# A change to a kernel

A Trainium2 kernel in Tile. Each change is traced through the code before it is run; then its result is given, and at the end why.

## The reference

~~~python
import math
import jax, jax.numpy as jnp
from jax import lax
import numpy as np
D_MODEL = 2048
BATCH = 1
SEQ = 512
DEPTH = 2
D_FOURIER = D_MODEL // 2
FOURIER_GROUPS = 8
FOURIER_GROUP_DIM = D_FOURIER // FOURIER_GROUPS
V_HEAD_DIM = 128
D_ATTN = D_MODEL // 2
N_HEADS = D_ATTN // V_HEAD_DIM
QK_NOPE_DIM = 128
QK_ROPE_DIM = 64
QK_HEAD_DIM = QK_NOPE_DIM + QK_ROPE_DIM
Q_LORA_RANK = D_MODEL // 4
KV_LORA_RANK = D_MODEL // 8
D_MIX = D_FOURIER + D_ATTN
IN_SPLITS = (D_FOURIER, D_FOURIER, Q_LORA_RANK, KV_LORA_RANK, QK_ROPE_DIM, D_ATTN)
D_IN = sum(IN_SPLITS)
ROPE_THETA = 10000.0
Q_BLOCK = 128
NORM_EPS = 1e-6
DEEPNORM_ALPHA = (2 * DEPTH) ** 0.25
DEEPNORM_BETA = (8 * DEPTH) ** -0.25
kernel_name = "hybrid_fnet_mla_deepnorm_adaln"
def _layernorm(x, g=None, b=None):
    xf = x.astype(jnp.float32)
    mu = jnp.mean(xf, axis=-1, keepdims=True)
    var = jnp.mean(jnp.square(xf - mu), axis=-1, keepdims=True)
    y = (xf - mu) * lax.rsqrt(var + NORM_EPS)
    if g is not None:
        y = y * g.astype(jnp.float32) + b.astype(jnp.float32)
    return y.astype(x.dtype)
def _rmsnorm(x, g):
    xf = x.astype(jnp.float32)
    y = xf * lax.rsqrt(jnp.mean(jnp.square(xf), axis=-1, keepdims=True) + NORM_EPS)
    return (y * g.astype(jnp.float32)).astype(x.dtype)
def _rope_tables(positions, dtype):
    inv_freq = ROPE_THETA ** (-jnp.arange(0, QK_ROPE_DIM, 2, dtype=jnp.float32) / QK_ROPE_DIM)
    ang = positions.astype(jnp.float32)[..., None] * inv_freq
    return jnp.cos(ang).astype(dtype), jnp.sin(ang).astype(dtype)
def _apply_rope(x, cos, sin):
    x1, x2 = jnp.split(x, 2, axis=-1)
    return jnp.concatenate([x1 * cos - x2 * sin, x2 * cos + x1 * sin], axis=-1)
def _fourier_mix(u, w_fmix):
    B, S, _ = u.shape
    ug = u.reshape(B, S, FOURIER_GROUPS, FOURIER_GROUP_DIM).astype(jnp.float32)
    f = jnp.real(jnp.fft.fftn(ug, axes=(1, 3), norm="ortho")).astype(u.dtype)
    y = jnp.einsum("bsgc,gcd->bsgd", f, w_fmix)
    return y.reshape(B, S, D_FOURIER)
def _mla_attention(q_nope, q_rope, k_nope, k_rope, v):
    B, S, H, _ = q_nope.shape
    nb = S // Q_BLOCK
    scale = 1.0 / math.sqrt(QK_HEAD_DIM)
    qn = q_nope.reshape(B, nb, Q_BLOCK, H, QK_NOPE_DIM).transpose(1, 0, 2, 3, 4)
    qr = q_rope.reshape(B, nb, Q_BLOCK, H, QK_ROPE_DIM).transpose(1, 0, 2, 3, 4)
    def block(args):
        qn_b, qr_b = args
        s = (jnp.einsum("bqhd,bkhd->bhqk", qn_b, k_nope)
             + jnp.einsum("bqhr,bkr->bhqk", qr_b, k_rope)).astype(jnp.float32) * scale
        p = jax.nn.softmax(s, axis=-1).astype(v.dtype)
        return jnp.einsum("bhqk,bkhd->bqhd", p, v)
    o = lax.map(block, (qn, qr))
    return o.transpose(1, 0, 2, 3, 4).reshape(B, S, H * V_HEAD_DIM)
def setup_inputs(seed: int = 0) -> dict:
    key = jax.random.key(seed)
    ks = jax.random.split(key, 16)
    f32 = jnp.float32
    x = jax.random.normal(ks[0], (BATCH, SEQ, D_MODEL), f32)
    c = jax.random.normal(ks[1], (BATCH, D_MODEL), f32)
    offs = jax.random.randint(ks[2], (BATCH, 1), 0, SEQ, dtype=jnp.int32)
    positions = (jnp.arange(SEQ, dtype=jnp.int32)[None, :] + offs).astype(jnp.int32)
    w_ada = jax.random.normal(ks[3], (DEPTH, D_MODEL, 3 * D_MODEL), f32) * D_MODEL ** -0.5
    b_ada = 0.02 * jax.random.normal(ks[4], (DEPTH, 3 * D_MODEL), f32)
    w_in = jax.random.normal(ks[5], (DEPTH, D_MODEL, D_IN), f32) * D_MODEL ** -0.5
    q_norm = 1.0 + 0.02 * jax.random.normal(ks[6], (DEPTH, Q_LORA_RANK), f32)
    w_q_b = jax.random.normal(ks[7], (DEPTH, Q_LORA_RANK, N_HEADS * QK_HEAD_DIM), f32) * Q_LORA_RANK ** -0.5
    kv_norm = 1.0 + 0.02 * jax.random.normal(ks[8], (DEPTH, KV_LORA_RANK), f32)
    w_kv_b = jax.random.normal(ks[9], (DEPTH, KV_LORA_RANK, N_HEADS * (QK_NOPE_DIM + V_HEAD_DIM)), f32) * KV_LORA_RANK ** -0.5
    w_fmix = jax.random.normal(ks[10], (DEPTH, FOURIER_GROUPS, FOURIER_GROUP_DIM, FOURIER_GROUP_DIM), f32) * FOURIER_GROUP_DIM ** -0.5
    w_out = jax.random.normal(ks[11], (DEPTH, D_MIX, D_MODEL), f32) * (D_MIX ** -0.5 * DEEPNORM_BETA)
    ln_g = 1.0 + 0.02 * jax.random.normal(ks[12], (DEPTH, D_MODEL), f32)
    ln_b = 0.02 * jax.random.normal(ks[13], (DEPTH, D_MODEL), f32)
    return {"x": x, "c": c, "positions": positions, "w_ada": w_ada, "b_ada": b_ada,
            "w_in": w_in, "q_norm": q_norm, "w_q_b": w_q_b, "kv_norm": kv_norm,
            "w_kv_b": w_kv_b, "w_fmix": w_fmix, "w_out": w_out, "ln_g": ln_g, "ln_b": ln_b}
def reference(x, c, positions, w_ada, b_ada, w_in, q_norm, w_q_b, kv_norm, w_kv_b,
              w_fmix, w_out, ln_g, ln_b):
    B, S, D = x.shape
    cos, sin = _rope_tables(positions, x.dtype)
    cos_q, sin_q = cos[:, :, None, :], sin[:, :, None, :]
    c_act = jax.nn.silu(c)
    split_pts = list(np.cumsum(IN_SPLITS)[:-1])
    for l in range(DEPTH):
        mod = c_act @ w_ada[l] + b_ada[l]
        shift, scale, gate = jnp.split(mod, 3, axis=-1)
        h = _layernorm(x) * (1.0 + scale[:, None, :]) + shift[:, None, :]
        p = h @ w_in[l]
        u_f, z_f, cq, ckv, k_r, z_a = jnp.split(p, split_pts, axis=-1)
        y_f = _fourier_mix(u_f, w_fmix[l]) * jax.nn.silu(z_f)
        q = (_rmsnorm(cq, q_norm[l]) @ w_q_b[l]).reshape(B, S, N_HEADS, QK_HEAD_DIM)
        q_nope, q_rope = q[..., :QK_NOPE_DIM], _apply_rope(q[..., QK_NOPE_DIM:], cos_q, sin_q)
        kv = (_rmsnorm(ckv, kv_norm[l]) @ w_kv_b[l]).reshape(B, S, N_HEADS, QK_NOPE_DIM + V_HEAD_DIM)
        k_nope, v = kv[..., :QK_NOPE_DIM], kv[..., QK_NOPE_DIM:]
        k_rope = _apply_rope(k_r, cos, sin)
        y_a = _mla_attention(q_nope, q_rope, k_nope, k_rope, v) * jax.nn.silu(z_a)
        y = jnp.concatenate([y_f, y_a], axis=-1) @ w_out[l]
        x = _layernorm(DEEPNORM_ALPHA * x + gate[:, None, :] * y, ln_g[l], ln_b[l])
    return x
_drawn_inputs = setup_inputs
def setup_inputs(seed=0):
    import zlib
    import numpy as np
    out = dict(_drawn_inputs(seed))
    spreads = {}
    factors = {'b_ada': 7.037, 'q_norm': 8.0, 'w_q_b': 4.681, 'kv_norm': 8.0}
    for name, (base, spread) in spreads.items():
        noise = np.random.default_rng([zlib.crc32(name.encode()), seed]).standard_normal(out[name].shape)
        drawn = base * np.exp(spread * noise) if base else spread * noise
        out[name] = __import__('jax').numpy.asarray(drawn.astype(out[name].dtype))
    for name, factor in factors.items():
        out[name] = (out[name] * factor).astype(out[name].dtype)
    return out
~~~

## The kernel

This version passes the check below. Parts that the changes do not touch are left out, as marked.

~~~python
import math
from contextlib import ExitStack
import concourse.bass as bass
import concourse.tile as tile
from concourse import mybir
from concourse.masks import make_identity
from concourse._compat import with_exitstack
F32 = mybir.dt.float32
F32R = mybir.dt.float32r
I32 = mybir.dt.int32
AF = mybir.ActivationFunctionType
ALU = mybir.AluOpType
# ... lines 13 to 15 left out
P = 128
S = 512
D = 2048
NT = S // P
NK = D // P
H = 8
G = 8
DEPTH = 2
DIN = 3904
U0, Z0, CQ0, CKV0, ZA0 = 0, 1024, 2048, 2560, 2880
# ... lines 26 to 44 left out
class Stream:
# ... lines 46 to 48 left out
    def ahead(self, raw, conv):
        self.ar, self.ac = raw, conv
    def add(self, u):
        self.units.append(u)
    def next(self):
        self.start(1)
        self.pos += 1
        return self.units[self.pos - 1].out
    def start(self, extra=0):
        i, n = self.pos, len(self.units) if self.limit is None else self.limit
        for j in range(i, min(n, i + extra + self.ac)):
            self.units[j].conv()
        for j in range(i, min(n, i + extra + self.ar)):
            self.units[j].load()
@with_exitstack
def trunk_kernel(ctx: ExitStack, tc: tile.TileContext, x, c, positions, w_ada, b_ada, w_in, q_norm,
                 w_q_b, kv_norm, w_kv_b, w_fmix, w_out, ln_g, ln_b, dft, chan, invf, odds, out):
# ... lines 66 to 77 stand in the diff
    wrp = ctx.enter_context(tc.tile_pool(name="wrp", bufs=3))
    acp = ctx.enter_context(tc.tile_pool(name="acp", bufs=2))
    bp = ctx.enter_context(tc.tile_pool(name="bp", bufs=35))
    adp = ctx.enter_context(tc.tile_pool(name="adp", bufs=6))
    t2p = ctx.enter_context(tc.tile_pool(name="t2p", bufs=9))
    smp = ctx.enter_context(tc.tile_pool(name="smp", bufs=4))
# ... lines 84 to 90 left out
    def big(shape, dt=F32R):
        return bp.tile(shape, dt, tag="b", name=nm("b"))
    def wraw(shape):
        return wrp.tile(shape, F32, tag="wr", name=nm("wr"))
    def t2(shape, dt=F32):
        return t2p.tile(shape, dt, tag="t2", name=nm("t2"))
# ... lines 97 to 100 left out
    def pm():
        return psm.tile([P, 512], F32, tag="pm", name=nm("pm"))
    def f(ap):
        return ap.bitcast(F32)
    def split(hi, lo, src):
        A.copy(hi, src)
        V.tensor_tensor(lo, src, f(hi), op=ALU.subtract)
    def mm3(o, lh, ll, rh, rl, first, last):
        PE.matmul(o, lh, rh, start=first, stop=False)
        PE.matmul(o, lh, rl, start=False, stop=False)
        PE.matmul(o, ll, rh, start=False, stop=last)
# ... lines 112 to 122 left out
    for tb in range(NT):
# ... lines 124 to 131 left out
    odd = const.tile([1, 258], F32R, name="odd")
# ... lines 133 to 139 left out
    def rsqrt_eps(dst, src, n, tag, mul=1.0):
        t = sm(n, tag + "_v")
        V.tensor_scalar(t, src, mul, EPS, op0=ALU.mult, op1=ALU.add)
        GP.tensor_tensor(dst, t, mhalf[:, :n], op=ALU.pow)
    pv = pm()
    PE.transpose(out=pv[:, :108], in_=vec, identity=ident[:108, :108])
# ... lines 146 to 152 left out
    modT = [const.tile([P, 48], F32, name=f"modT{l}") for l in range(DEPTH)]
    def ada_load(l, r, nr, pieces):
# ... lines 155 to 159 left out
        for c0, n in pieces:
            (GP if l == 1 and c0 >= 32 * P else SP).dma_start(t[:, :, o:o + n],
# ... lines 162 to 164 left out
    def ada_finish(l, red, c0, n, parts):
        m, b = (t.rearrange("p (a k) -> p a k", k=16)[:, c0 // 16:c0 // 16 + parts, c0 % 16:c0 % 16 + n]
                for t in (modT[l], vecT[:, 48 * l:48 * l + 48]))
        V.tensor_tensor(m, red.rearrange("p (a k) -> p a k", a=parts), b, op=ALU.add)
    def ada_tiles(l, pieces):
        nr = 1024 // sum(n for _, n in pieces)
        t = []
        for r0 in range(0, NK, nr):
            if r0 == 12:
                st.units[0].load()
            t.append(ada_load(l, r0, nr, pieces))
        return t
    late = []
    def ada(l, pieces, cols, tiles=None):
        w = sum(n for _, n in pieces)
        nr = 1024 // w
        two = 2 if w <= 512 else 1
        acc = acp.tile([P, 1024], F32, tag="acc", name=nm("acc"))[:, :two * w].rearrange("p (a n) -> p a n", a=two)
        for r0 in range(0, NK, nr):
            t = tiles[r0 // nr] if tiles else ada_load(l, r0, nr, pieces)
            for r in range(r0, r0 + nr):
                a = acc[:, r % two]
                if r < two:
                    V.tensor_scalar(a, t[:, r - r0], cact[:, r:r + 1], None, op0=ALU.mult)
                else:
                    V.scalar_tensor_tensor(out=a, in0=t[:, r - r0], scalar=cact[:, r:r + 1], in1=a,
                                           op0=ALU.mult, op1=ALU.add)
            if r0 + nr < NK:
                yield
        def finish():
            red = sm(8, 'red')
            for i in range(0, w // P, 4 // two):
                ps = pm()
                n = min(4 // two, w // P - i)
                for j in range(n):
                    for a in range(two):
                        o = (j * two + a) * P
                        PE.transpose(out=ps[:, o:o + P], in_=acc[:, a, (i + j) * P:(i + j + 1) * P], identity=ident)
                V.tensor_reduce(red[:, i:i + n], ps[:, :n * two * P].rearrange("p (j q) -> p j q", j=n),
                                axis=AX.X, op=ALU.add)
            ada_finish(l, red[:, :w // P], *cols)
            if cols[0] == 40:
                ps = pm()
                PE.transpose(out=ps[0:16, 0:P], in_=modT[l][:, 32:48], identity=ident)
                row = t2([16, P])
                A.copy(row, ps[0:16, 0:P])
                SP.dma_start(gated[l:l + 1, :].rearrange("l (j q) -> (l j) q", q=P), row)
        late.append([DL0 if l == 0 and pieces[0][0] == SZ[0] * P else DLY, finish])
        yield
    def finish_late(steps=None):
        for e in list(late):
            if steps is not None:
                e[0] -= steps
            if steps is None or e[0] <= 0:
                late.remove(e)
                e[1]()
    def pairs(k0, nk):
        return [(k, min(2, k0 + nk - k)) for k in range(k0, k0 + nk, 2)]
    STEPS = [(sum(SZ[:i]), n) for i, n in enumerate(SZ)]
    def first_blocks(k, nk):
        return ([(k * P, nk * P), (D + k * P, nk * P)],
                (k, nk, 2))
    def chunks(nk):
        return [min(4, nk - i) for i in range(0, nk, 4)]
    def background():
        for k0, nk in STEPS[1:]:
# ... lines 231 to 238 left out
    bg = background()
    stop = [False]
    credit = [0.0]
    def bg_step(n):
        finish_late(1)
        credit[0] += n
        while credit[0] >= 0.999:
            credit[0] -= 1.0
            if not stop[0]:
                stop[0] = next(bg, False)
# ... lines 249 to 274 left out
        V.tensor_tensor(nmr, nmean, rstd, op=ALU.mult)
# ... lines 276 to 278 left out
        ps = pm()
        for tb in range(NT):
# ... lines 281 to 283 left out
    def make_h(l, src, k):
        t = t2([P, S])
        A.activation(t, src, AF.Identity, scale=modT[l][:, 16 + k:17 + k], bias=modT[l][:, k:k + 1])
        hk = big([P, 2, S])
        split(hk[:, 0], hk[:, 1], t)
        return hk
    for tb in range(NT):
        normalise(xt[tb])
    def dense(src, row0, col0, n, nr=2):
        def load():
            t = wraw([P, nr, n])
            SP.dma_start(t, src[row0:row0 + nr * P, col0:col0 + n].rearrange("(r p) c -> p r c", p=P))
            return t
        def conv(t):
            h, l = big([P, nr, n]), big([P, nr, n])
            split(h, l, t)
            return h, l
# ... lines 301 to 312 stand in the diff
            V.tensor_tensor(e[:, :, 1:64], c[:, :, 1:64], c[:, :, 127:64:-1], op=ALU.add)
            V.tensor_tensor(w[:, 520:1024].rearrange("p (g c) -> p g c", c=63), c[:, :, 1:64], c[:, :, 127:64:-1],
                            op=ALU.subtract)
            A.copy(e[:, :, 0], c[:, :, 0])
            A.copy(w[:, 512:520], c[:, :, 64])
            split(hi, lo, w)
            r = orow[:, k:k + 1]
            if k == 0:
                xacc[0] = acp.tile([P, 1024], F32, tag="acc", name=nm("xacc"))
                V.tensor_scalar(xacc[0][:, :520], w[:, :520], r, None, op0=ALU.mult)
            else:
                V.scalar_tensor_tensor(out=xacc[0][:, :520], in0=w[:, :520], scalar=r, in1=xacc[0][:, :520],
                                       op0=ALU.mult, op1=ALU.add)
            return hi, lo
        return Unit(load, conv)
# ... lines 328 to 332 left out
        A.activation(hi, src, AF.Copy, scale=g)
        V.scalar_tensor_tensor(out=lo, in0=src, scalar=g, in1=f(hi), op0=ALU.mult, op1=ALU.subtract)
    def wq_unit(l, h0, nh, off, n):
        def load():
            t = wraw([P, 4, nh, n])
            for k in range(4):
                SP.dma_start(t[:, k], w_q_b[l, k * P:(k + 1) * P, :].rearrange(
                    "p (h c) -> p h c", c=192)[:, h0:h0 + nh, off:off + n])
            return t.rearrange("p k h c -> p k (h c)")
        def conv(t):
            s = [big([P, 2, 2, nh * n]) for _ in range(2)]
            for k in range(4):
                scaled(s[k // 2][:, 0, k % 2], s[k // 2][:, 1, k % 2], t[:, k], gcol(l, k))
            return lambda a, k: s[k // 2][:, a, k % 2]
        return Unit(load, conv)
    def wkv_unit(l, h0):
        def load():
            t = wraw([P, 2, 512])
            SP.dma_start(t, w_kv_b[l, :, h0 * 256:h0 * 256 + 512].rearrange("(k p) c -> p k c", p=P))
            return t
        def conv(t):
            s = [big([P, 2, 512]) for _ in range(2)]
            for k in range(2):
                scaled(s[k][:, 0], s[k][:, 1], t[:, k], kcol(l, k))
            return lambda a, k: s[k][:, a].rearrange("p (h s c) -> p h s c", h=2, s=2)
# ... lines 358 to 368 stand in the diff
                st.add(dense(src, k2 * 256, c0, n))
    for l in range(DEPTH):
# ... lines 371 to 380 stand in the diff
                st.add(fold_unit(w_in[l], k))
            add_groups(w_in[l], [ZF[1], CQ, CKV])
            for k2 in range(8):
                if k2 in (0, 4):
                    st.add(wq_unit(l, k2, 4, 128, 64))
                st.add(dense(w_in[l], k2 * 256, *ZA[1]))
        for h0 in range(0, H, 2):
            st.add(wkv_unit(l, h0))
            st.add(wq_unit(l, h0, 2, 0, 128))
        add_groups(w_out[l], [(c0, 512) for c0 in range(0, D, 512)])
        ends.append(len(st.units))
    def tm_half(banks, w, act, k0, n, first, last, tbs=range(NT)):
        wh, wl = w
        nr = wh.shape[1]
        for tb in tbs:
            ts = slice(tb * P, (tb + 1) * P)
            for i in range(nr):
                a = act[k0 + i]
                mm3(banks[tb][:, :n], a[:, 0, ts], a[:, 1, ts], wh[:, i], wl[:, i],
                    first and i == 0, last and i == nr - 1)
    def fm_half(banks, w, act, k0, first, last):
        wh, wl = w
        nr = wh.shape[1]
        for j in range(4):
            js = slice(j * P, (j + 1) * P)
            for i in range(nr):
# ... lines 407 to 436 stand in the diff
        cw, nq, dt = [[None, None], [None, None]], [], []
        cc = big([P, 2, P], F32)
        GP.dma_start(cc, chan.rearrange("a p c -> p a c"))
        wf = big([P, G, P], F32)
        SP.dma_start(wf, w_fmix[l].rearrange("g m d -> m g d"))
        for hf in range(2):
            for a in range(3):
                lhs = big([P, P], F32)
                if a < 2:
                    for d in range(2):
                        V.tensor_copy(lhs[:, d * 64:d * 64 + 64], cc[:, a, 0:64])
                else:
                    V.tensor_copy(lhs, cc[:, 0, 64:65].broadcast_to([P, P]))
                ps = pm()
# ... lines 451 to 482 left out
        V.tensor_scalar(turns, turns, MAGIC, None, op0=ALU.subtract)
# ... lines 484 to 487 left out
        A.activation(cos_t, ang, AF.Sin, scale=0.5)
        V.tensor_tensor(cos_t, cos_t, cos_t, op=ALU.mult)
        V.tensor_scalar(cos_t, cos_t, -2.0, 1.0, op0=ALU.mult, op1=ALU.add)
        return cos_t, sin_t
    xT = []
    def make_xT(k0, k1):
        for k in range(k0, k1, 2):
# ... lines 495 to 498 left out
            for i in range(2):
                A.copy(t[:, i], transposed(xt, k + i))
            xT.append(t)
# ... lines 502 to 504 left out
    st.units[0].conv()
    st.units[1].load()
    make_xT(2, XE)
    for _ in ada(0, pieces0, cols0, tiles0):
        pass
    st.units[1].conv()
    finish_late()
    h = [None] * NK
    for k in range(SZ[0]):
# ... lines 514 to 519 stand in the diff
        for i in range(2):
            for x in range(2):
                o = (i * 2 + x) * P
                PE.transpose(out=ps[:, o:o + P], in_=xh[p + 2 * x][k // 8][:, ((k + i) % 8) * P:][:, :P],
                             identity=ident)
        for i in range(2):
            m = k + i
            A.activation(t[:, i].rearrange("p x t -> p (x t)"), ps[:, i * 256:i * 256 + 256], AF.Identity,
                         scale=modT[1][:, 16 + m:17 + m], bias=modT[1][:, m:m + 1])
        V.tensor_tensor(v[:, :, 0], t[:, :, 0], t[:, :, 1], op=ALU.add)
        V.tensor_tensor(v[:, :, 1], t[:, :, 0], t[:, :, 1], op=ALU.subtract)
        if p == 0:
            A.copy(orow[:, k:k + 2], v[:, :, 1, 0])
# ... lines 533 to 539 left out
    cw = dt = xh = None
    hold = [None]
    early = []
    for l in range(DEPTH):
        sums = {}
        def tm_group(g, work=lambda: None, ada=0):
            banks = [pa() for _ in range(NT)]
# ... lines 547 to 552 left out
        def first_group():
            banks = [pa() for _ in range(4)]
            def part(w, k0, p, last):
                wh, wl = w
                for j in range(4):
                    js = slice(j * P, (j + 1) * P)
# ... lines 559 to 571 left out
            for k2 in range(NE, 8):
                fm_half(banks, st.next(), h, k2 * 2, False, k2 == 7)
            return banks
        def fm_group(work=lambda: None, ada=0):
            banks = [pa() for _ in range(4)]
            for k2 in range(8):
                fm_half(banks, st.next(), h, k2 * 2, k2 == 0, k2 == 7)
                bg_step(ada)
                if k2 < 7:
# ... lines 581 to 626 stand in the diff
                wh, wl = st.next()
                for p in range(2):
                    es, os_ = slice(p * P, p * P + P), slice(256 + p * P, 256 + p * P + P)
                    for bank, ts, cs in ((e[p], es, slice(256, 520)), (b[p], es, slice(0, 256)),
                                         (o[p], os_, slice(520, 1024))):
                        mm3(bank[:, :cs.stop - cs.start], h[k][:, 0, ts], h[k][:, 1, ts], wh[:, cs], wl[:, cs],
                            k == 0, k == NK - 1)
            un = big([P, 2, 2, 2, P])
            GP.memset(f(un), 0.0)
            ue, uo = [], []
            for p in range(2):
                t = big([P, 2, 512])
                split(t[:, 0, 256:512], t[:, 1, 256:512], e[p][:, 0:256])
                split(un[:, 0, p, 0, 120:128], un[:, 0, p, 1, 120:128], e[p][:, 256:264])
                ue.append(t)
            for p in range(2):
                t = big([P, 2, 8, 64])
                split(t[:, 0, :, 1:64], t[:, 1, :, 1:64], o[p][:, :504].rearrange("p (g c) -> p g c", c=63))
                for a in range(2):
                    V.memset(f(t[:, a, :, 0]), 0.0)
                uo.append(t.rearrange("p a g c -> p a (g c)"))
            for p in range(2):
                split(ue[p][:, 0, 0:256], ue[p][:, 1, 0:256], b[p][:, 0:256])
            onesr = t2([P, P], F32R)
            V.memset(f(onesr), 1.0)
            xa = big([P, 1024])
            xl = big([P, 1024])
            split(xa[:, :520], xl[:, :520], xacc[0][:, :520])
            xr = big([1, 2, 512])
            for c0, c1 in ((0, 256), (256, 520)):
                ps = pm()
                PE.matmul(ps[:, :c1 - c0], onesr, xa[:, c0:c1], start=True, stop=False)
                PE.matmul(ps[:, :c1 - c0], onesr, xl[:, c0:c1], start=False, stop=True)
                split(xr[0:1, 0, c0:c0 + 256], xr[0:1, 1, c0:c0 + 256], ps[0:1, 0:256])
                if c1 == 520:
                    split(un[0:1, 1, 0, 0, 120:128], un[0:1, 1, 0, 1, 120:128], ps[0:1, 256:264])
            return ue, uo, un, xr
        def fourier_folded(u):
            ue, uo, un, xr = u
            def cosines(dst, kk, rr, n):
                ps = pm()
                for k in range(2):
                    mm3(ps[:, 0:258], kk[k][0], kk[k][1], dt[k][:, 0, 0:258], dt[k][:, 1, 0:258], k == 0, False)
                for a in range(2):
                    PE.matmul(ps[:, 0:258], rr[a], odd, start=False, stop=a == 1)
                split(dst[:, 0, 0:n], dst[:, 1, 0:n], ps[:, 0:n])
            an = big([P, 2, S])
            cosines(an, [(un[:, 0, k, 0], un[:, 0, k, 1]) for k in range(2)], [un[0:1, 1, 0, a] for a in range(2)], 258)
            yield
            for b in range(4):
                bs = slice(b * P, b * P + P)
                at = big([P, 2, S])
                cosines(at, [(ue[k][:, 0, bs], ue[k][:, 1, bs]) for k in range(2)], [xr[0:1, a, bs] for a in range(2)], 257)
                ps = pm()
                for k in range(2):
                    mm3(ps[:, 0:256], uo[k][:, 0, bs], uo[k][:, 1, bs], dt[k][:, 0, 256:512], dt[k][:, 1, 256:512],
                        k == 0, k == 1)
                split(at[:, 0, 257:512], at[:, 1, 257:512], ps[:, 1:256])
                yield
                yf.append(big([P, 2, S], F32))
                for i in range(2):
                    g = 2 * b + i
                    y = yf[-1][:, i]
                    gs = slice((g % 4) * P, (g % 4) * P + P)
                    c, s_, n = cw[0][g // 4], cw[1][g // 4], nq[g // 4]
                    pp, pq = pm(), pm()
                    mm3(pp[:, 0:258], c[:, 0, gs], c[:, 1, gs], at[:, 0, 0:258], at[:, 1, 0:258], True, False)
                    mm3(pp[:, 0:258], n[:, 0, gs], n[:, 1, gs], an[:, 0, 0:258], an[:, 1, 0:258], False, True)
                    mm3(pq[:, 0:256], s_[:, 0, gs], s_[:, 1, gs], at[:, 0, 256:512], at[:, 1, 256:512], True, True)
                    ev = t2([P, 258])
                    A.copy(ev, pp[:, 0:258])
                    V.tensor_tensor(y[:, 1:256], ev[:, 1:256], pq[:, 1:256], op=ALU.subtract)
                    V.tensor_tensor(y[:, 257:512], ev[:, 1:256], pq[:, 1:256], op=ALU.add)
                    V.tensor_copy(y[:, 0:257:256], ev[:, 0:257:256])
                    yield
        def gates():
            for j in range(8):
                sz = t2([P, S])
                SP.dma_start(sz, szd[H + j])
                yj = yf[j // 2][:, j % 2]
                V.tensor_tensor(yj, yj, sz, op=ALU.mult)
                yield
        def unfolded(banks, dst):
            for j in range(4):
                t, z = t2([P, S]), t2([P, S])
                A.copy(t, banks[j])
                V.tensor_tensor(z[:, 0:256], t[:, 0:256], t[:, 256:512], op=ALU.add)
                V.tensor_tensor(z[:, 256:512], t[:, 0:256], t[:, 256:512], op=ALU.subtract)
                A.activation(z, z, AF.Silu, scale=0.5)
                SP.dma_start(szd[dst + j], z)
        def runner(gen, n=1):
            def run():
                for _ in range(n):
                    next(gen, None)
            return run
# ... lines 722 to 739 stand in the diff
                for tb in range(2):
                    b = t2([P, S])
                    A.copy(b[:, :nt], src[tb + 2][:, :nt])
                    V.tensor_tensor(p[tb], src[tb][:, :nt], b[:, :nt], op=ALU.add)
                    V.tensor_tensor(p[tb + 2], src[tb][:, :nt], b[:, :nt], op=ALU.subtract)
            half = 0.5 if l else 1.0
            ssq = sm(4, 'ssq')
            for tb in range(NT):
                junk = t2([P, 512])
                A.activation(junk[:, :n], p[tb][:, :n], AF.Square, accum_out=ssq[:, tb:tb + 1])
            rstd = sm(4, 'rrstd')
            rsqrt_eps(rstd, ssq, 4, 'rms', half * half / n)
            for tb in range(NT):
                V.tensor_scalar(p[tb][:, :n], p[tb][:, :n], rstd[:, tb:tb + 1], half, op0=ALU.mult, op1=ALU.mult)
# ... lines 754 to 790 left out
        def latent_q(src):
            p = latent(src, 512, 512)
            yield
            cq.extend(to_feat(p, k) for k in range(4))
        def latent_kv(src):
            p = latent(src, 256, 320)
            kb = rotary_key(p)
            yield
            ckv.extend(to_feat(p, k) for k in range(2))
            yield
            krs.append(transposed_key(kb))
        y = []
        qrs, vs, qs, ks = {}, {}, {}, {}
        def rotary_queries(n):
            pending = []
            for i, (hh, tb) in enumerate((hh, tb) for hh in range(0, H, 4) for tb in range(NT)):
# ... lines 807 to 832 left out
                def transposes(qb=qb, qr=qr, ts=ts):
                    pt = pm()
# ... lines 835 to 906 left out
        def weighted(hd, qh, pts):
# ... lines 908 to 916 left out
            if qh == 1:
                yg = t2([P, S])
                V.tensor_tensor(yg, py, sz, op=ALU.mult)
                t = big([P, 2, S])
                split(t[:, 0], t[:, 1], yg)
                y.append(t)
        def spill(zg, zs):
            for j in range(4):
                SP.dma_start(szd[zg * 4 + j], zs[j])
        if l == 0:
            for step, (k0, nk) in enumerate(STEPS):
                final = k0 + nk == NK
                if step > 0:
# ... lines 930 to 953 stand in the diff
                    s_ = [sums[g][tb // 2][:, tb % 2] for tb in range(NT)]
                    for tb in range(NT):
                        if k0 == 0:
                            A.copy(s_[tb], banks[tb][:, :n])
                        else:
                            V.tensor_tensor(s_[tb], s_[tb], banks[tb][:, :n], op=ALU.add)
                    return s_
                if step == 0:
# ... lines 962 to 1003 stand in the diff
            with tc.issue_after(hold[0]):
                banks = fm_group(ada=G0)
            unfolded(banks, H)
            cw, nq, dt = folded_constants(1)
            st.ahead(4, 2)
            fb = fourier_folded(u_pass())
            unfolded(fm_group(runner(fb, FW)), H + 4)
            drain(fb)
            gt = gates()
            lq = latent_q(tm_group(CQ, runner(gt)))
            drain(gt)
            next(lq)
            lkv = latent_kv(tm_group(CKV, runner(lq), G1))
            next(lkv)
            rq = rotary_queries(1)
# ... lines 1019 to 1021 left out
            next(rq)
            unfolded(fm_group(last, G1), 4)
            drain(lkv)
        project(0)
        drain(rq)
        todo = [(hd, qh) for hd in range(H) for qh in range(2)]
        es, pts = {}, {}
        for i in range(len(todo) + WL):
            if i < len(todo):
                hd, qh = todo[i]
                if l == 0:
                    bg_step(AP)
                es[i] = scores(hd, qh)
                if qh == 1 and hd % 2 == 0 and hd + 2 < H:
# ... lines 1036 to 1043 stand in the diff
            if 0 <= i - WL:
                weighted(*todo[i - WL], pts.pop(i - WL))
        st.limit = ends[l]
        rt = [[None, None] for _ in range(NT)]
        stats = [bns() for _ in range(NT)]
        lgb = {}
        def residual(g, tb, bank, gb):
            r = rt[tb][g // 2][:, (g % 2) * 512:(g % 2) * 512 + 512]
            V.tensor_tensor(bank, bank, gb, op=ALU.mult)
            V.scalar_tensor_tensor(out=r, in0=r, scalar=ALPHA, in1=bank, op0=ALU.mult, op1=ALU.add)
            V.bn_stats(stats[tb][:, g], r)
        def finish_rows(tb):
# ... lines 1056 to 1058 left out
            n = 512 if l == 1 and tb == NT - 1 else 1024
            for c0 in range(0, D, n):
                j, cs = c0 // 1024, slice(c0 % 1024, c0 % 1024 + n)
                t = rt[tb][j][:, cs]
                V.scalar_tensor_tensor(out=t, in0=t, scalar=mv[:, 0:1], in1=lgb[0][j][:, cs],
                                       op0=ALU.subtract, op1=ALU.mult)
                V.scalar_tensor_tensor(out=t, in0=t, scalar=rstd, in1=lgb[1][j][:, cs], op0=ALU.mult, op1=ALU.add,
                                       accum_out=sums[:, j:j + 1] if l == 0 else None)
                if l == 0:
                    GP.dma_start(xs[ts, c0:c0 + n], t)
                else:
                    SP.dma_start(out[0, ts, c0:c0 + n], t)
            if l == 0:
                normalise(rt[tb], sums if tb != ROWS[-1] else None)
        for g in range(4):
            gs = slice(g * 512, (g + 1) * 512)
            gb = t2([P, 512])
            if l == 0 or g > 0:
                SP.dma_start(gb, gated[l:l + 1, gs].broadcast_to([P, 512]))
            if g < 3:
                banks = [pa() for _ in range(NT)]
                for k2 in range(8):
                    tm_half(banks, st.next(), y, k2 * 2, 512, k2 == 0, k2 == 7)
                    if g == 0:
                        tb, j = k2 // 2, k2 % 2
                        rt[tb][j] = big([P, 1024], F32)
                        SP.dma_start(rt[tb][j], (x[0] if l == 0 else xs)[tb * P:(tb + 1) * P,
                                                                         j * 1024:(j + 1) * 1024])
                    if l == 0 or g == 0:
                        bg_step(CP)
                if l == 1 and g == 0:
                    drain(bg)
                    finish_late()
                    SP.dma_start(gb, gated[l:l + 1, gs].broadcast_to([P, 512]))
                for tb in range(NT):
                    residual(g, tb, banks[tb], gb)
            else:
                if l == 0:
                    while not stop[0]:
                        bg_step(1)
                    finish_late()
                banks = [pa() for _ in range(NT)]
                for k2 in range(KO):
                    tm_half(banks, st.next(), y, k2 * 2, 512, k2 == 0, False)
                ws = [st.next() for _ in range(KO, 8)]
                for i, src in enumerate((ln_g, ln_b)):
                    lgb[i] = [adp.tile([P, 1024], F32, tag='ada', name=nm('lgb')) for _ in range(2)]
                    for j in range(2):
                        SP.dma_start(lgb[i][j], src[l:l + 1, j * 1024:(j + 1) * 1024].broadcast_to([P, 1024]))
                for tb in ROWS if l == 0 else range(NT):
# ... lines 1109 to 1127 left out
def _shape_constants():
# ... lines 1129 to 1138 left out
    chan = (np.stack([np.cos(b), np.sin(b)]) / 256.0).astype(np.float32)
# ... lines 1140 to 1142 left out
def kernel(**inputs):
# ... lines 1144 to 1156 left out
    for name, a in given.items():
        arrays[f"in_{name}_dram"] = a
        args.append(nc.dram_tensor(f"in_{name}_dram", a.shape, _mybir.dt.from_np(a.dtype), kind="ExternalInput").ap())
    for i, (shape, dtype) in enumerate(_OUTS):
        dt = _mybir.dt.from_np(_np.dtype(dtype))
        args.append(nc.dram_tensor(f"out_{i}_dram", shape, dt, kind="ExternalOutput").ap())
# ... lines 1163 to 1169 left out
~~~

## The check

Each version is built for the chip and then run in the instruction-level simulator with its race detector on. The run must end, and the outputs must be finite and agree with the reference within bounds. A version can fail by a data race, a semaphore race, a deadlock, NaN or inf, wrong values, a read of memory that it has not written, or a refusal by the build. The simulator fills memory that was never written with NaN and refuses most reads of bytes that still belong to an earlier tile. Tile gives a tile its slot at its first write; tiles of one tag take their slots in the order in which the code first writes them, while other ready work may be reordered; a deadlock over slots is found when the kernel is built.

## Change 1, to the kernel above

~~~diff
--- before.py
+++ after.py
@@ -66,12 +66,12 @@
     nc = tc.nc
     SZ = [1, 2, 3, 4, 6]
     LEADS = [0.5, 0.6, 0.7, 0.5, 0.5]
-    ZP, ZL, AP, CP, G0, G1 = 0.5, 1.0, 1.0, 1.4, 0.8, 1.6
+    ZP, ZL, AP, CP, G0, G1 = 0.3, 0.5, 1.2, 2.3, 0.8, 1.6
     DL0, DLY = 2, 3
     KO = 2
     NE, HA = 5, 2
     ROWS, LR = [0, 2, 1, 3], 600
-    FW, UAH = 2, 6
+    FW, UAH, UA0, YS = 2, 6, 4, 4
     XE, RN0, PL, WL = 8, 2, 1, 2
     V, A, GP, PE, SP = nc.vector, nc.scalar, nc.gpsimd, nc.tensor, nc.sync
     const = ctx.enter_context(tc.tile_pool(name="const", bufs=1))
@@ -301,12 +301,14 @@
         return Unit(load, conv)
     orow = const.tile([P, NK], F32, name="orow")
     xacc = [None]
-    def fold_unit(src, k):
+    def fold_unit(src, k, act=None):
         def load():
             t = wraw([P, 1024])
             SP.dma_start(t, src[k * P:(k + 1) * P, U0:U0 + 1024])
             return t
         def conv(t):
+            if act is not None:
+                h[k] = act(k)
             w, hi, lo = big([P, 1024], F32), big([P, 1024]), big([P, 1024])
             c = t.rearrange("p (g c) -> p g c", c=P)
             e = w[:, 0:512].rearrange("p (g c) -> p g c", c=64)
@@ -358,11 +360,11 @@
         return Unit(load, conv)
     st = Stream(4, 2)
     ends = []
-    CQ, CKV, UA, UB = (CQ0, 512), (CKV0, 320), (U0, 512), (U0 + 512, 512)
+    CQ, CKV = (CQ0, 512), (CKV0, 320)
     ZF = [(Z0, 512), (Z0 + 512, 512)]
     ZA = [(ZA0, 512), (ZA0 + 512, 512)]
-    FIRST = [UA, UB, CQ, CKV] + ZF + ZA
-    LAST = [UA, CQ, CKV, UB] + ZF + ZA
+    FIRST = [CQ, CKV] + ZF + ZA
+    LAST = [CQ, CKV] + ZA + ZF
     def add_groups(src, groups):
         for c0, n in groups:
             for k2 in range(8):
@@ -371,10 +373,12 @@
         if l == 0:
             for k0, nk in STEPS:
                 for g in FIRST if k0 + nk < NK else LAST:
-                    for i, (k, n) in enumerate(pairs(k0, nk)):
-                        if k0 + nk == NK and g == ZA[1] and i in (0, 4 // RN0):
-                            st.add(wq_unit(l, 4 * (i > 0), 4, 128, 64))
+                    for k, n in pairs(k0, nk):
                         st.add(dense(w_in[l], k * P, *g, n))
+            for k in range(NK):
+                st.add(fold_unit(w_in[l], k, lambda k: first_eo(k)))
+            for k in range(2):
+                st.add(wq_unit(l, 4 * k, 4, 128, 64))
         else:
             add_groups(w_in[l], [ZA[0], ZF[0]])
             for k in range(NK):
@@ -407,30 +411,10 @@
                 a = act[k0 + i]
                 mm3(banks[j], wh[:, i, js], wl[:, i, js], a[:, 0], a[:, 1],
                     first and i == 0, last and i == nr - 1)
-    def fourier_weights(l):
-        cw, dt = [[None, None], [None, None]], []
-        cc = big([P, 2, P], F32)
-        GP.dma_start(cc, chan.rearrange("a p c -> p a c"))
-        wf = big([P, G, P], F32)
-        SP.dma_start(wf, w_fmix[l].rearrange("g m d -> m g d"))
-        for hf in range(2):
-            for a in range(2):
-                ps = pm()
-                PE.matmul(ps, cc[:, a], wf[:, hf * 4:hf * 4 + 4].rearrange("p g d -> p (g d)"),
-                          start=True, stop=True)
-                t = big([P, 2, 512])
-                split(t[:, 0], t[:, 1], ps)
-                cw[a][hf] = t
-        for k in range(2):
-            t = big([P, 2, S])
-            for a in range(2):
-                GP.dma_start(t[:, a], dft[a, k * P:(k + 1) * P, :])
-            dt.append(t)
-        return cw, dt
     def folded_constants(l):
         def keep(shape, dt=F32R):
             n[0] += 1
-            if n[0] <= 6:
+            if n[0] <= (6 if l else 4):
                 return adp.tile(shape, dt, tag="ada", name=nm("fc"))
             return big(shape, dt)
         n = [0]
@@ -514,6 +498,15 @@
         h[k] = make_h(0, xT[k // 2][:, k % 2], k)
     st.start()
     make_xT(XE, NK)
+    def first_eo(k):
+        t, v = t2([P, S]), t2([P, S])
+        A.activation(t, xT[k // 2][:, k % 2], AF.Identity, scale=modT[0][:, 16 + k:17 + k], bias=modT[0][:, k:k + 1])
+        V.tensor_tensor(v[:, 0:256], t[:, 0:256], t[:, 256:512], op=ALU.add)
+        V.tensor_tensor(v[:, 256:512], t[:, 0:256], t[:, 256:512], op=ALU.subtract)
+        A.copy(orow[:, k:k + 1], v[:, 256:257])
+        hk = big([P, 2, S])
+        split(hk[:, 0], hk[:, 1], v)
+        return hk
     def pair_h(p, k):
         ps = pm()
         t, v = t2([P, 2, 2, P]), t2([P, 2, 2, P])
@@ -581,46 +574,6 @@
                     work()
             return banks
         yf = []
-        def fourier(ug, u):
-            for j in range(4):
-                js = slice(j * P, (j + 1) * P)
-                ps, pt = pm(), pm()
-                for k in range(2):
-                    mm3(ps[:, 0:258], u[k][:, 0, js], u[k][:, 1, js], dt[k][:, 0, 0:258], dt[k][:, 1, 0:258],
-                        k == 0, False)
-                for a in range(2):
-                    PE.matmul(ps[:, 0:258], u[2][0:1, a, js], odd, start=False, stop=a == 1)
-                for k in range(2):
-                    mm3(pt[:, 0:256], u[2 + k][:, 0, js], u[2 + k][:, 1, js], dt[k][:, 0, 256:512],
-                        dt[k][:, 1, 256:512], k == 0, k == 1)
-                at = big([P, 2, S])
-                split(at[:, 0, 0:257], at[:, 1, 0:257], ps[:, 0:257])
-                split(at[:, 0, 257:512], at[:, 1, 257:512], pt[:, 1:256])
-                yield
-                if j % 2 == 0:
-                    yf.append(big([P, 2, S], F32))
-                y = yf[-1][:, j % 2]
-                cwt, swt = cw[0][ug], cw[1][ug]
-                pp, pq = pm(), pm()
-                mm3(pp[:, 0:258], cwt[:, 0, js], cwt[:, 1, js], at[:, 0, 0:258], at[:, 1, 0:258], True, True)
-                mm3(pq[:, 0:256], swt[:, 0, js], swt[:, 1, js], at[:, 0, 256:512], at[:, 1, 256:512], True, True)
-                ev = t2([P, 258])
-                A.copy(ev, pp[:, 0:258])
-                V.tensor_tensor(y[:, 1:256], ev[:, 1:256], pq[:, 1:256], op=ALU.subtract)
-                V.tensor_tensor(y[:, 257:512], ev[:, 1:256], pq[:, 1:256], op=ALU.add)
-                V.tensor_copy(y[:, 0:257:256], ev[:, 0:257:256])
-                yield
-        def folded(src):
-            u = [None] * 4
-            for k in range(2):
-                b, e, o = t2([P, S]), t2([P, S]), t2([P, S])
-                A.copy(b, src[k + 2])
-                V.tensor_tensor(e, src[k], b, op=ALU.add)
-                V.tensor_tensor(o, src[k], b, op=ALU.subtract)
-                for i, v in ((k, e), (k + 2, o)):
-                    u[i] = big([P, 2, 512])
-                    split(u[i][:, 0], u[i][:, 1], v)
-            return u
         def u_pass():
             e, o, b = [pa(), pa()], [pa(), pa()], [pm(), pm()]
             for k in range(NK):
@@ -722,18 +675,14 @@
         def drain(gen):
             for _ in gen:
                 pass
-        def gate_f(zg, zs):
-            for j in range(4):
-                y = yf[zg * 2 + j // 2][:, j % 2]
-                V.tensor_tensor(y, y, zs[j], op=ALU.mult)
-        def silu(banks, dst=None):
-            zs = [t2([P, S]) if dst is None else dst[j] for j in range(4)]
-            for j in range(4):
-                A.activation(zs[j], banks[j], AF.Silu)
-            return zs
         def latent(src, n, nt):
-            if l == 0:
+            if l == 0 and nt == 320:
                 p = src
+            elif l == 0:
+                t = [big([P, 2, nt], F32) for _ in range(2)]
+                p = [t[tb // 2][:, tb % 2] for tb in range(NT)]
+                for tb in range(NT):
+                    A.copy(p[tb], src[tb])
             else:
                 t = [big([P, 2, nt], F32) for _ in range(2)]
                 p = [t[tb % 2][:, tb // 2] for tb in range(NT)]
@@ -930,24 +879,22 @@
                     finish_late()
                 for k in range(k0, k0 + nk) if step else ():
                     h[k] = make_h(0, xT[k // 2][:, k % 2], k)
-                if final:
-                    cw, dt = fourier_weights(0)
                 left = [0 if final else float(sum(NK // (1024 // (256 * n)) for n in chunks(STEPS[step + 1][1])))]
-                pace = left[0] / (8.0 * len(pairs(k0, nk)) * LEADS[step])
+                pace = left[0] / (6.0 * len(pairs(k0, nk)) * LEADS[step])
                 def k_group(g, banks, work=lambda: None):
                     n = g[1]
-                    k00, k01 = (0, NK) if g == UA else (k0, k0 + nk)
+                    k00, k01 = (0, NK) if g == CQ else (k0, k0 + nk)
                     for k, nr in pairs(k0, nk):
                         w = st.next()
                         p_ = min(pace, left[0])
                         left[0] -= p_
-                        bg_step(p_ if p_ > 0 else ZL if final else ZP)
+                        bg_step(p_ if p_ > 0 else 0 if g == LAST[-1] and final else ZL if final else ZP)
                         if g in ZF or g in ZA:
                             fm_half(banks, w, h, k, k == k00, k + nr == k01)
                         else:
                             tm_half(banks, w, h, k, n, k == k00, k + nr == k01)
                         work()
-                    if g == UA:
+                    if g == CQ:
                         return banks
                     if k0 == 0:
                         sums[g] = [big([P, 2, n], F32) for _ in range(2)]
@@ -962,42 +909,35 @@
                     keep = [pa() for _ in range(NT)]
                 if not final:
                     for i, g in enumerate(FIRST):
-                        k_group(g, keep if g == UA else [pm() for _ in range(NT)])
+                        k_group(g, keep if g == CQ else [pm() for _ in range(NT)])
                         if step == 0 and i == 3:
                             cos_t, sin_t = rotary_tables()
                     continue
                 def pas():
                     return [pa() for _ in range(NT)]
-                def pieces(gen, then=iter(())):
-                    def run():
-                        next(then, None)
-                        for _ in range(2):
-                            next(gen, None)
-                    return run
-                fa = fourier(0, folded(k_group(UA, keep)))
-                pq = k_group(CQ, [pm() for _ in range(NT)])
-                pkv = k_group(CKV, pas(), pieces(fa))
-                lq = latent_q(pq)
+                lq = latent_q(k_group(CQ, keep))
                 next(lq)
-                ub = k_group(UB, pas(), pieces(fa, lq))
-                drain(fa)
-                lkv = latent_kv(pkv)
+                lkv = latent_kv(k_group(CKV, pas(), runner(lq)))
                 next(lkv)
-                fb = fourier(1, folded(ub))
-                for i, g in enumerate(ZF):
-                    zs = k_group(g, pas(), pieces(fb, lkv))
-                    silu(zs, zs)
-                    if i == 0:
-                        gate_f(0, zs)
+                for i, (g, dst) in enumerate(zip(LAST[2:], (0, 1, 2, 3))):
+                    if i == 3:
+                        finish_late()
+                        st.ahead(4, UA0)
+                    zs = k_group(g, pas(), runner(lkv) if i == 0 else lambda: None)
+                    for j in range(4):
+                        A.activation(zs[j], zs[j], AF.Silu)
+                    spill(dst, zs)
+                drain(lkv)
+                cw, nq, dt = folded_constants(0)
+                u = u_pass()
+                st.ahead(4, 2)
+                fb, rq = fourier_folded(u), rotary_queries(1)
+                for i in range(8):
+                    next(fb, None)
+                    next(rq, None)
+                    next(fb, None)
                 drain(fb)
-                gate_f(1, zs)
-                rq = rotary_queries(RN0)
-                for i, g in enumerate(ZA):
-                    zs = k_group(g, pas(), runner(rq) if i else lambda: None)
-                    silu(zs, zs)
-                    spill(i, zs)
-                    if i == 0:
-                        next(rq)
+                gt = gates()
         else:
             unfolded(first_group(), 0)
             st.ahead(4, UAH)
@@ -1036,8 +976,10 @@
                     project(hd + 2)
             if 0 <= i - PL < len(todo):
                 pts[i - PL] = probs_T(es.pop(i - PL))
-            if i < 4:
-                for k in range(2 * i, 2 * i + 2):
+            next(gt, None)
+            next(gt, None)
+            if YS <= i < YS + 4:
+                for k in range(2 * (i - YS), 2 * (i - YS) + 2):
                     t = big([P, 2, S])
                     split(t[:, 0], t[:, 1], yf[k // 2][:, k % 2])
                     y.insert(k, t)
~~~

### Trace

1. Hunks in order.
 - Constants: ZP, ZL, AP, CP change the background pace; UA0 and YS are new.
 - `fold_unit` gains `act`, which sets `h[k]` inside `conv`.
 - UA and UB leave FIRST and LAST. LAST becomes CQ, CKV, ZA, ZF.
 - Layer 0's branch that fills the stream now ends with 16 fold units and two `wq_unit`s.
 - `fourier_weights` goes. `keep` takes 4 slots of tag "ada" in layer 0.
 - `first_eo` is new: two t2 tiles, `orow`, one big tile.
 - `fourier`, `folded`, `gate_f` and `silu` go. `latent` copies CQ out of PSUM.
 - `k_group` keeps CQ in the pa banks. The final step is rewritten around `u_pass`, `fourier_folded` and `gates`.
 - The score loop steps `gt` and moves the y inserts to i = 4..7.

2. Stream order. In the final step (k0=10, nk=6) each group adds 3 dense units, so 18 in the order CQ, CKV, ZA0, ZA1, ZF0, ZF1. Consumption is `k_group(CQ, keep)`, `k_group(CKV, ...)`, then `LAST[2:]`: the same order. `u_pass` takes 16 with `wh, wl = st.next()`. Two wq units remain for `rotary_queries(1)`.
 Do eight `next(rq)` calls take exactly both? Its body is partly left out. Layer 1 places wq units before dense 0 and dense 4 of ZA[1] and starts with one `next(rq)` before that group, so one call per (hh, tb) item fits: items 1 and 5 take weights. Eight calls cover 2×4 items. `project(0)` then meets wkv, wq as added. The orders agree.

3. CQ in PSUM. `keep` is four pa banks. `k00, k01 = (0, NK) if g == CQ` gives start only at k=0 and stop only at k+nr=16. Other groups of steps 0..3 use `pm()`, so no second start flag lands in a kept bank. After the last pair `latent` runs `A.copy(p[tb], src[tb])`, a legal ScalarE read of PSUM into F32 SBUF. Later `pas()` tiles wait for that reader. CKV has nt=320 and still receives its SBUF sums. Closed.

4. Latent generators. `next(lq)` normalises. `runner(lq)` in CKV extends `cq` after the first pair. `runner(lkv)` in ZA0 has 3 calls: ckv, then krs, then nothing. All precede `rotary_queries`. `cos_t, sin_t` come at step 0, i=3, which FIRST of length six still reaches.

5. Names. `h` inside `conv` is an item assignment on the enclosing list, which exists before any fold conv runs. `first_eo` is reached through a lambda and defined before the loop. `gt` is set in both layers. `nq` is assigned before `fourier_folded` runs. Closed by these lines.

6. Is `h[k]` overwritten while dense groups still read h[10..15]? During ZF1 the setting is `st.ahead(4, UA0)`. At its first unit q, conv reaches q+4, folds 0 and 1; at q+2 it reaches q+6, fold 3. Only h[0..3] are replaced. Folds 10 and up are converted in `u_pass`, after the last dense read. With two ahead in ZF0, conv never passes ZF1's second unit, so no fold comes earlier.

7. Arithmetic of `first_eo`. v[0:256] = t[n]+t[n+256], v[256:512] = the difference. `u_pass` reads even rows at p*128 and odd rows at 256+p*128. Layer 1's `pair_h` pairs block p with p+2, the same pairing, with no half. `orow` gets v[:, 256:257], the odd row of token 0; layer 1 copies `v[:, :, 1, 0]` for p=0, the same row. `xacc` multiplies by it after `h[k] = act(k)`, so it is written first. The scale matches layer 1's folded path. In the z path the two layers differ in that layer 0's z is unfolded, and there Silu is applied without 0.5. Correct.

8. Gates through DRAM. `spill(dst, zs)` writes szd[4*dst+j]: ZA0, ZA1 to 0..7, ZF0, ZF1 to 8..15. `gates` reads `szd[H + j]`, 8..15. Layer 1 already writes those rows, so the extent is enough. Every row is written before the score loop reads it.

9. y order. Two `next(gt)` per i finish the 8 gates at i=3. The inserts run at i=4..7, so yf is gated first. At i=3 `weighted` has appended one head; insert at 0 and 1 pushes it right, and so on to k=7. Heads stay after the eight Fourier entries. Layer 1 drained `gt` earlier, and the late insert is harmless there too.

10. Could the acp slots (2) lock? `xacc` holds one from fold 0 to its split in `u_pass`. The other may hold an unfinished background acc. A third acc while xacc lives would wait. Before the folds: `finish_late()` at i==3, and `0 if g == LAST[-1] and final` adds no credit, so credit stays below 0.999 and no new `ada` begins. `u_pass`, `fourier_folded` and these rq calls show no `bg_step`. So at most one acc plus xacc. With CP=2.3, about six steps fall between an ada's end and its delayed finish; a 1024-wide piece has 16 steps, so two slots suffice at that width. The widths in `background` are left out.

11. adp slots (6): layer 0 keeps 4 constants until `drain(fb)`; no ada load occurs meanwhile, and lgb's four come after the background ends. Closed.

12. Big slots (35), taking xT as 8 big tiles (its allocation is left out). At ZF1's first unit: xT 8, h 6, cq/ckv/krs about 7, sums 2, dense 6 = 29. Fold 0 adds hk, w, hi, lo = 33, then w leaves: 32. Fold 1's `act` is xT[0]'s last reader, so hk takes its place; w, hi, lo reach 35. The bound is met, and the dense tiles leave by matmuls that need no later tile. Constants: folds 12, xT 6, 7, cc, wf and 4 constants = 31 plus lhs. `u_pass`: 29 plus 4 = 33, falling as xT empties.

13. The Fourier and rotary overlap at i=5 takes at most 7 + constants 4 + converted units 6 + ue/uo/xr 5 + an 1 + at 1 + yf 4 = 28, plus rotated queries. Four such tiles give 32; eight would give 36. Their allocation is left out. Even at 36, the waiting query tile is not needed for the last reads of ue, uo and xr, which are traced before it and free their slots; an earlier tile would have to depend on it for a cycle. No cycle is shown.

14. PSUM at `u_pass`: four pa and two pm; fold conv uses none. Later pm tiles are short-lived. `u_pass` accumulates each bank as one group with start at k=0.

15. Weighing. No certain fault was found. The riskiest new access is `xacc` sharing acp with the background, closed by `finish_late()` and the zero credit in ZF1; next is the big pool, closed only as far as the printed lines go. A deadlock over slots is the remaining risk. The forecast is a pass.

Verdict before the run: it passes the check (chance of passing: 75 in 100).

### Result

The version produced NaN or inf.

~~~text
NonfiniteError: gated_131 has 65536 nan elements, 100%
~~~

## Trying a fix

`gated_131` is likely the DRAM tensor `gated`. The 65536 elements fit the 128 x 512 broadcast read into `gb`: that piece of the row was never written. The write stands in `finish` for `cols[0] == 40`, three `bg_step` calls after its piece ends. Layer 0's gate holds 2048 x 2048 weights, 32 tiles of [P, 1024], so 32 background steps. Spare credit before the read is now 14 x 0.3 + 15 x 0.5 + 16 x 1.2 = 30.9; the old constants and groups gave 9.5 + 24 + 16 = 49.5. The lower ZP and ZL, fewer groups and the zero in ZF1 set it off, so layer 0's g = 0 read precedes the write. It must follow. Moving it behind group 0 keeps the new pace; layer 1 already does so. No other printed read shares the slip.

~~~diff
--- before.py
+++ after.py
@@ -1016,5 +1016,5 @@
             gs = slice(g * 512, (g + 1) * 512)
             gb = t2([P, 512])
-            if l == 0 or g > 0:
+            if g > 0:
                 SP.dma_start(gb, gated[l:l + 1, gs].broadcast_to([P, 512]))
             if g < 3:
@@ -1029,6 +1029,7 @@
                     if l == 0 or g == 0:
                         bg_step(CP)
-                if l == 1 and g == 0:
-                    drain(bg)
+                if g == 0:
+                    if l == 1:
+                        drain(bg)
                     finish_late()
                     SP.dma_start(gb, gated[l:l + 1, gs].broadcast_to([P, 512]))
~~~

Group 0 adds 8 x 2.3 = 18.4 credits, 49.3 in all. By the count the gate's last piece ends at k2 = 0, its finish runs at k2 = 3, and `finish_late()` flushes anything left before the read. The old version had to finish the gate within 49.5, so even a hidden order of pieces leaves little doubt. `gb` takes its t2 slot later, as in layer 1. The risk left is a later fault that the NaN hid; a pass is likely. Chance of passing: 83 in 100.

The patched version passed the check.

The pass bears out that the load of `gb` read `gated` row 0 before that row was written. The patched version was not run on a chip. The read now follows group 0's eight `bg_step(CP)` calls, which cures the fault, though pace still sets that order in layer 0; the 32 steps assume a piece order left out of `background`. By the same count, restoring `ZL` to 1.0 would give 38.4 credits ahead of the old place of the read; that was not tried. The added layer-0 `finish_late()` was not tested alone.

## Why change 1 failed

Tile derives dependencies from traced order, so a read of `gated` traced before the `SP.dma_start` in `finish` does not wait for it. Layer 0's read at `g = 0` tests nothing; only the faster background kept the write ahead of it before the change. A chip would be harmed too (not run): by the code's order, the residual would multiply by whatever DRAM held.

The trace in hindsight. No step visited the read of `gated`. Step 1 noted that `ZP, ZL, AP, CP` "change the background pace", but no step asked what consumes the background's result and by when. Step 10 looked at the same credit only for `acp` slots, and treated `0 if g == LAST[-1] and final` as a protection, although it also withholds gate progress. Step 15 therefore named the wrong risks.

The printed `if l == 0 or g > 0:` stands against layer 1's explicit `drain(bg)` and `finish_late()` before its `g = 0` read. Summing layer 0's credit up to that line would have raised the alarm.

The run was reached, so the build found no slot deadlock, the risk step 15 ranked.

To carry over. When a change lowers the pace or the number of calls of a background generator, or moves a reader of its results earlier, list each buffer it writes and sum the credit up to the first traced read. A read guarded only by pace is ordered after its write only where the pace has the write traced first.
